# A change to a kernel

A Trainium2 kernel in raw Bass. Each change is traced through the code before it is run; then its result is given, and at the end why.

## The inputs

From the reference program:

~~~python
D_MODEL = 1024
BATCH = 1
SEQ = 1024
DEPTH = 1
MEM_LEN = 256
RMS_EPS = 1e-5
SSM_HEADS = 8
SSM_HEAD_DIM = 64
SSM_WIDTH = SSM_HEADS * SSM_HEAD_DIM
SSM_STATE = 128
SSM_GROUPS = 2
CONV_WIDTH = 4
CHUNK = 128
CONV_CH = SSM_WIDTH + 2 * SSM_GROUPS * SSM_STATE
ATTN_HEADS = 8
KV_HEADS = 2
Q_PER_KV = ATTN_HEADS // KV_HEADS
HEAD_DIM = 64
ATTN_WIDTH = ATTN_HEADS * HEAD_DIM
KV_WIDTH = KV_HEADS * HEAD_DIM
WINDOW = 128
BLOCK = WINDOW
QKV_COLS = ATTN_WIDTH + 2 * KV_WIDTH
MIX_WIDTH = SSM_WIDTH + ATTN_WIDTH
IN_COLS = SSM_WIDTH + CONV_CH + SSM_HEADS + QKV_COLS
REL_BUCKETS = 32
REL_MAX_DIST = 128
CROSS_HEADS = 4
CROSS_HEAD_DIM = 128
CROSS_WIDTH = CROSS_HEADS * CROSS_HEAD_DIM
N_EXPERTS = 32
TOP_K = 4
D_FF = D_MODEL
SWIGLU_ALPHA = 1.702
SWIGLU_LIMIT = 7.0
MOE_BLOCK = 128
kernel_name = "hybrid_ssd_swa_sink_t5_memxattn_moe"
_drawn_inputs = setup_inputs
def setup_inputs(seed: int = 0) -> dict:
    key = jax.random.key(seed)
    ks = iter(jax.random.split(key, 40))
    L = DEPTH
    f32 = jnp.float32
    def nrm(shape, scale):
        return jax.random.normal(next(ks), shape, f32) * scale
    def gain(shape):
        return 1.0 + nrm(shape, 0.05)
    dt0 = jnp.exp(jax.random.uniform(next(ks), (L, SSM_HEADS), f32)
                  * (math.log(0.1) - math.log(0.001)) + math.log(0.001))
    dt_bias = dt0 + jnp.log(-jnp.expm1(-dt0))
    a_log = jnp.log(jax.random.uniform(next(ks), (L, SSM_HEADS), f32, minval=1.0, maxval=16.0))
    return {
        "x": nrm((BATCH, SEQ, D_MODEL), 1.0),
        "mem": nrm((BATCH, MEM_LEN, D_MODEL), 1.0),
        "g_mix": gain((L, D_MODEL)),
        "w_in": nrm((L, D_MODEL, IN_COLS), D_MODEL ** -0.5),
        "b_qkv": nrm((L, QKV_COLS), 0.02),
        "conv_w": nrm((L, CONV_WIDTH, CONV_CH), CONV_WIDTH ** -0.5),
        "conv_b": nrm((L, CONV_CH), 0.02),
        "dt_bias": dt_bias,
        "a_log": a_log,
        "d_skip": gain((L, SSM_HEADS)),
        "g_ssm_out": gain((L, SSM_WIDTH)),
        "attn_sinks": nrm((L, ATTN_HEADS), 0.5),
        "rel_bias": nrm((REL_BUCKETS, ATTN_HEADS), 0.5),
        "w_out": nrm((L, MIX_WIDTH, D_MODEL), MIX_WIDTH ** -0.5),
        "b_out": nrm((L, D_MODEL), 0.02),
        "g_cross": gain((L, D_MODEL)),
        "g_mem": gain((L, D_MODEL)),
        "w_q_cross": nrm((L, D_MODEL, CROSS_WIDTH), D_MODEL ** -0.5),
        "w_kv_cross": nrm((L, D_MODEL, 2 * CROSS_WIDTH), D_MODEL ** -0.5),
        "w_o_cross": nrm((L, CROSS_WIDTH, D_MODEL), CROSS_WIDTH ** -0.5),
        "g_ffn": gain((L, D_MODEL)),
        "w_router": nrm((L, D_MODEL, N_EXPERTS), D_MODEL ** -0.5),
        "b_router": nrm((L, N_EXPERTS), 0.01),
        "w1": nrm((L, N_EXPERTS, D_MODEL, 2 * D_FF), D_MODEL ** -0.5),
        "b1": nrm((L, N_EXPERTS, 2 * D_FF), 0.01),
        "w2": nrm((L, N_EXPERTS, D_FF, D_MODEL), D_FF ** -0.5),
        "b2": nrm((L, N_EXPERTS, D_MODEL), 0.01),
        "g_final": gain((D_MODEL,)),
    }
def setup_inputs(seed=0):
    import zlib
    import numpy as np
    out = dict(_drawn_inputs(seed))
    spreads = {}
    factors = {'attn_sinks': 7.283, 'g_cross': 3.336, 'b1': 8.0, 'b2': 8.0}
    for name, (base, spread) in spreads.items():
        noise = np.random.default_rng([zlib.crc32(name.encode()), seed]).standard_normal(out[name].shape)
        drawn = base * np.exp(spread * noise) if base else spread * noise
        out[name] = jnp.asarray(drawn.astype(out[name].dtype))
    for name, factor in factors.items():
        out[name] = (out[name] * factor).astype(out[name].dtype)
    return out
~~~

## The kernel

This version passes the check below. Parts that the changes do not touch are left out, as marked.

~~~python
from contextlib import ExitStack
import math
import numpy as np
# ... lines 4 to 9 stand in the diff
ALU = mybir.AluOpType
ACT = mybir.ActivationFunctionType
AX_X = mybir.AxisListType.X
P = 128
D = 1024
SEQ = 1024
NT = SEQ // P
KD = D // P
# ... lines 18 to 20 left out
SH, SP_, SW = 8, 64, 512
# ... lines 22 to 29 left out
NE, TOPK = 32, 4
FF2 = 2048
ALPHA, LIMIT = 1.702, 7.0
PASS = 256
REGION = 1024
MAX_PASSES = NE + SEQ * TOPK // PASS
# ... lines 36 to 41 stand in the diff
        ctx.callback(self.give_back)
    def give_back(self):
        self.nc.clear_and_free_semaphores(list(self.made.values()))
        self.nc.all_engine_barrier()
    def __getitem__(self, name):
# ... lines 47 to 52 stand in the diff
    return ap.unsqueeze(1).to_broadcast([P, n, width])
def row_bcast(ap, n):
    return ap.partition_broadcast(P)
def rstd_of(pool, consts, out, mean_square, n, step, done, at):
    pool.tensor_tensor(out, mean_square, consts[:, 0, 0:n], ALU.add).then_inc(step, 1)
    pool.wait_ge(step, at)
    pool.tensor_tensor(out, out, consts[:, 1, 0:n], ALU.pow).then_inc(done, 1)
def mixer_stage(nc, a, h, scratch):
    with ExitStack() as ctx:
        sb = lambda n, s, d=F32: ctx.enter_context(nc.sbuf_tensor(n, s, d))
        s = Signals(nc, ctx, "mx")
        w_in = sb("w_in_sb", [P, KD, IN_COLS])
        w_out = sb("w_out_sb", [P, KD, D])
# ... lines 66 to 83 left out
        uT = sb("uT", [P, KD, P])
# ... lines 85 to 96 left out
        (draw, nabs, ex, w1p, rest, rw, lnw, dt, av, acs, nacs, ea, te, cd) = (d8[:, i, :] for i in range(14))
        stat = sb("stat", [P, 8])
        norm_c = sb("norm_c", [P, 2, 2])
        spare = sb("spare", [P, 2])
# ... lines 101 to 110 left out
        ps = [ctx.enter_context(nc.psum_tensor(f"mx_b{i}", [P, 512], F32)) for i in range(8)]
# ... lines 112 to 115 left out
        def _(sp):
# ... lines 117 to 125 left out
            for g in range(2):
                rows = w_out_d[SW + 256 * g:SW + 256 * (g + 1), :]
# ... lines 128 to 130 left out
        def _(pool):
# ... lines 132 to 141 left out
            def met():
                pool.tensor_tensor(spare[:, 1:2], norm_c[:, 0, 0:1], norm_c[:, 0, 0:1], ALU.add)
# ... lines 144 to 167 left out
        def _(act):
# ... lines 169 to 183 left out
            src = scratch["bias_rows"]
# ... lines 185 to 191 left out
            def met():
                act.activation(spare[:, 0:1], ident[:, 0:1], ACT.Copy)
# ... lines 194 to 359 left out
        def _(dve):
# ... lines 361 to 369 left out
            with dve.Fori(0, NT) as t:
# ... lines 371 to 390 left out
                dve.scalar_tensor_tensor(rest, w1p, -1.0, ex, ALU.add, ALU.subtract).then_inc(s["rest"], 1)
# ... lines 392 to 429 left out
                        dve.tensor_copy(cd[:, 0:4], ps[2][:, P - 1::P]).then_inc(s["last"], 1)
                        dve.tensor_copy(cd[:, 4:8], ps[3][:, P - 1::P]).then_inc(s["last"], 1)
# ... lines 432 to 463 left out
                dve.tensor_tensor(hd(xs[:, :]), hd(xs[:, :]), over_heads(d_skip, 8, SP_), ALU.mult).then_inc(s["skip"], 1)
                dve.wait_ge(s["yoff"], t + 1)
                dve.wait_ge(s["ea"], t + 1)
                dve.tensor_tensor(hd(y[:, :]), hd(ps[3][:, :]), over_heads(ea, 8, SP_), ALU.mult).then_inc(s["y0"], 1)
                dve.wait_ge(s["y0"], t + 1)
                dve.wait_ge(s["skip"], t + 1)
                dve.tensor_tensor(y[:, :], y[:, :], xs[:, :], ALU.add).then_inc(s["y1"], 1)
                dve.wait_ge(s["y1"], t + 1)
                dve.wait_ge(s["ydiag"], t + 1)
                dve.tensor_tensor(y[:, :], y[:, :], ps[2][:, :], ALU.add).then_inc(s["y2"], 1)
# ... lines 474 to 476 left out
                dve.tensor_tensor(hd(state[:, :]), hd(state[:, :]), over_heads(cd, 8, SP_), ALU.mult).then_inc(s["st_dec"], 1)
                dve.wait_ge(s["st_dec"], t + 1)
                dve.wait_ge(s["st_ps"], t + 1)
                dve.tensor_tensor(state[:, :], state[:, :], ps[0][:, :], ALU.add).then_inc(s["state"], 1)
                dve.wait_ge(s["rstd_g"], t + 1)
                dve.tensor_tensor(y2[:, :].rearrange("p (g n) -> p g n", g=2), y[:, :].rearrange("p (g n) -> p g n", g=2),
                                  over_heads(stat[:, 4:6], 2, 256), ALU.mult).then_inc(s["yn"], 1)
                dve.wait_ge(s["yT_ps"], t + 1)
                dve.tensor_tensor(catT[:, 0:4, :], ps[1][:, :].rearrange("p (c n) -> p c n", c=4),
                                  over_heads(g_ssm[:, :], 4, P), ALU.mult).then_inc(s["cat0"], 1)
                dve.wait_ge(s["mixed"], t + 1)
                dve.wait_ge(s["resid"], t + 1)
                for n in range(2):
                    hn = h[:, bass.ds(t, 1), 512 * n:512 * n + 512].rearrange("p a d -> p (a d)")
                    dve.tensor_tensor(hn, ps[6 + n][:, :], hn, ALU.add).then_inc(s["h1"], 1)
def cross_stage(nc, a, h, gates, plan_row, scratch):
    with ExitStack() as ctx:
        sb = lambda n, s, d=F32: ctx.enter_context(nc.sbuf_tensor(n, s, d))
        s = Signals(nc, ctx, "cx")
        w_kv = sb("w_kv_sb", [P, KD, 2 * XH * XD])
        w_q = sb("w_q_sb", [P, KD, XH * XD])
        w_o = sb("w_o_sb", [P, XH, D])
        w_r = sb("w_router_sb", [P, KD, NE])
        ident = sb("ident2", [P, P])
# ... lines 501 to 507 stand in the diff
        slots = sb("slots", [P, NT, TOPK], I32)
        zero_slots = sb("zero_slots", [P, NE * REGION // P, 2], I32)
        mem = sb("mem_rows", [P, 2, D])
        memT = sb("memT", [P, KD, MEM])
        kxT = sb("kxT", [P, XH, MEM])
        vx = sb("vx", [P, 2, XH * XD])
        stat = sb("stat2", [P, 12])
        norm_c = sb("norm_c2", [P, 2, 2])
        spare = sb("spare2", [P, 2])
        xn = sb("xn", [P, D])
        uT = sb("uT2", [P, KD, P])
# ... lines 519 to 524 left out
        rows = sb("moe_rows", [P, D])
# ... lines 526 to 539 left out
        (c_up, n_pass, n_cum, before, tmp, e_hot) = (pl[:, i, :] for i in range(6))
# ... lines 541 to 545 left out
        bias_all = sb("bias_all", [NE, FF2 + D])
        bias_parts = sb("bias_parts", [NE, 3, FF2 + D], BF16)
        ps = [ctx.enter_context(nc.psum_tensor(f"cx_b{i}", [P, 512], F32)) for i in range(8)]
        block = ctx.enter_context(nc.Block())
        c4 = lambda ap: ap.rearrange("p (c n) -> p c n", c=4)
        tile_of = lambda t: h[:, bass.ds(t, 1), :].rearrange("p a d -> p (a d)")
        @block.sync
        def _(sp):
            sp.dma_start(ident[:, :], a["c_ident"]).then_inc(s["consts"], 16)
            sp.dma_start(upper[:, :], a["c_upper"]).then_inc(s["consts"], 16)
            sp.dma_start(mem[:, :, :], a["mem"][0].rearrange("(m p) d -> p m d", p=P)).then_inc(s["mem"], 16)
            sp.dma_start(w_kv[:, :, :], a["w_kv_cross"][0].rearrange("(k p) n -> p k n", p=P)).then_inc(s["w_kv"], 16)
# ... lines 558 to 566 stand in the diff
            sp.wait_ge(s["bias_parts"], 5)
            sp.dma_start(scratch["bias_parts"].rearrange("e j n -> e (j n)"), bias_parts[:, :, :].rearrange("e j n -> e (j n)")).then_inc(s["parts_out"], 16)
            with sp.Fori(0, NT) as t:
                sp.wait_ge(s["rows"], t + 1)
                sp.dma_start(scratch["rows"][bass.ds(t * P, P), :], rows[:, :]).then_inc(s["rows_out"], 16)
            sp.wait_ge(s["rows_out"], 16 * NT)
            sp.wait_ge(s["parts_out"], 16)
            sp.wait_ge(s["plan"], 4)
            sp.dma_start(scratch["plan"], plan[0:MAX_PASSES + 1, :]).then_inc(s["plan_out"], 16)
            sp.wait_ge(s["plan_out"], 16)
            sp.dma_start(plan_row[0:1, :], scratch["plan"].rearrange("(a p) c -> a (p c)", a=1)).then_inc(s["plan_in"], 16)
            sp.wait_ge(s["plan_in"], 16)
        @block.gpsimd
        def _(pool):
# ... lines 581 to 585 left out
            pool.iota(iota_e[:, :], [[1, NE]], base=0, channel_multiplier=0, allow_small_or_imprecise_dtypes=True).then_inc(s["setup"], 1)
# ... lines 587 to 592 left out
            pool.dma_start(scratch["slot_table"].rearrange("(p f) a -> p (f a)", p=P), zero_slots[:, :, :].rearrange("p f a -> p (f a)")).then_inc(s["table_clear"], 16)
# ... lines 594 to 607 left out
        def _(act):
            act.wait_ge(s["mem"], 16)
            for m in range(2):
                act.activation((xn, rows)[m][:, :], mem[:, m, :], ACT.Square, scale=1 / 32, accum_out=stat[:, m:m + 1]).then_inc(s["mem_ss"], 1)
            act.wait_ge(s["mem_rstd"], 1)
            for m in range(2):
                act.activation(mem[:, m, :], mem[:, m, :], ACT.Copy, scale=stat[:, 2 + m:3 + m]).then_inc(s["mem_n"], 1)
            act.wait_ge(s["kx_ps"], 1)
            for n in range(2):
                act.activation(kxT[:, 2 * n:2 * n + 2, :], ps[2 + n][:, :].rearrange("p (c n) -> p c n", c=2), ACT.Copy).then_inc(s["kxT"], 1)
            def met():
                act.activation(spare[:, 0:1], ident[:, 0:1], ACT.Copy)
            with act.Fori(0, NT) as t:
                act.wait_ge(s["uTr"], 2 * t)
                met()
                act.activation(xn[:, :], tile_of(t), ACT.Square, scale=1 / 32, accum_out=stat[:, 4:5]).then_inc(s["ss"], 1)
                act.wait_ge(s["rstd"], t + 1)
                met()
                act.activation(xn[:, :], tile_of(t), ACT.Copy, scale=stat[:, 5:6]).then_inc(s["xn"], 1)
                act.wait_ge(s["q_ps"], t + 1)
                act.activation(q_tok[:, :], ps[2][:, :], ACT.Copy).then_inc(s["q_tok"], 1)
                act.wait_ge(s["qT_ps"], t + 1)
                act.activation(qT[:, :, :], c4(ps[3][:, :]), ACT.Copy).then_inc(s["qT"], 1)
                act.wait_ge(s["negm"], t + 1)
                for j in range(XH):
                    act.activation(pr[:, j, :], ps[4 + j // 2][:, MEM * (j % 2):MEM * (j % 2) + MEM], ACT.Exp, scale=XD ** -0.5,
                                   bias=sm[:, 1, j:j + 1], accum_out=sm[:, 2, j:j + 1]).then_inc(s["pexp"], 1)
                act.wait_ge(s["pT_ps"], t + 1)
                act.activation(pT[:, 0, :, :], c4(ps[6][:, :]), ACT.Copy).then_inc(s["pT0"], 1)
                act.wait_ge(s["oT_ps"], t + 1)
                act.activation(oT[:, :, :], c4(ps[2][:, :]), ACT.Copy).then_inc(s["oT"], 1)
                act.wait_ge(s["h2"], 2 * t + 2)
# ... lines 640 to 648 stand in the diff
        def _(pe):
            pe.wait_ge(s["consts"], 32)
            pe.wait_ge(s["mem_n"], 2)
# ... lines 652 to 659 left out
            for j in range(XH):
                for k in range(KD):
                    m = pe.matmul(ps[2 + j // 2][:, MEM * (j % 2):MEM * (j % 2) + MEM], w_kv[:, k, XD * j:XD * j + XD], memT[:, k, :],
                                  start=k == 0, stop=k == KD - 1)
# ... lines 664 to 673 left out
            with pe.Fori(0, NT) as t:
                pe.wait_ge(s["xn"], t + 1)
                pe.wait_ge(s["uTr"], 2 * t)
# ... lines 677 to 679 left out
                pe.wait_ge(s["uT"], 2 * t + 2)
# ... lines 681 to 702 left out
                for j in range(XH):
                    for half in range(2):
                        m = pe.matmul(ps[2][:, P * j:P * j + P], vx[:, half, XD * j:XD * j + XD], pT[:, half, j, :],
                                      start=half == 0, stop=half == 1)
# ... lines 707 to 712 left out
                m.then_inc(s["o_ps"], 1)
                pe.wait_ge(s["rows"], t + 1)
                for k in range(KD):
# ... lines 716 to 722 stand in the diff
                pe.wait_ge(s["mask_b"], t + 1)
                pe.matmul(ps[6][:, 0:NE], before_b[:, :], mask_b[:, :], start=True, stop=True).then_inc(s["rank_ps"], 1)
                pe.matmul(ps[7][:, 0:NE], ones_b[:, :], mask_b[:, :], start=True, stop=True).then_inc(s["count_ps"], 1)
        @block.vector
        def _(dve):
# ... lines 728 to 734 stand in the diff
                                      over_heads(gains[:, 0, 4 * n:4 * n + 4], 4, P), ALU.mult).then_inc(s["memT"], 1)
            dve.wait_ge(s["vx_ps"], 1)
            for half in range(2):
                dve.tensor_copy(vx[:, half, :], ps[4 + half][:, :]).then_inc(s["vx"], 1)
            dve.wait_ge(s["bias_all"], 32)
            dve.tensor_copy(bias_parts[:, 0, :], bias_all[:, :]).then_inc(s["bias_parts"], 1)
            for j in range(1, 3):
                dve.wait_ge(s["bias_parts"], 2 * j - 1)
                dve.tensor_tensor(bias_all[:, :], bias_all[:, :], bias_parts[:, j - 1, :],
                                  ALU.subtract).then_inc(s["bias_parts"], 1)
# ... lines 745 to 751 stand in the diff
                dve.wait_ge(s["xnT"], t + 1)
                for n in range(2):
                    dve.tensor_tensor(uT[:, 4 * n:4 * n + 4, :], c4(ps[n][:, :]), over_heads(gains[:, 1, 4 * n:4 * n + 4], 4, P),
                                      ALU.mult).then_inc(s["uT"], 1)
# ... lines 756 to 764 left out
                dve.tensor_tensor(pr[:, :, :], pr[:, :, :], over_heads(sm[:, 3, :], 4, MEM), ALU.mult).then_inc(s["probs"], 1)
                dve.wait_ge(s["pT_ps"], t + 1)
                dve.tensor_copy(pT[:, 1, :, :], c4(ps[7][:, :])).then_inc(s["pT1"], 1)
                dve.wait_ge(s["o_ps"], t + 1)
# ... lines 769 to 778 stand in the diff
                met()
                dve.max(mx[:, :], lg[:, :]).then_inc(s["mx"], 1)
                dve.wait_ge(s["mx"], t + 1)
                dve.tensor_scalar(stat[:, 8:9], mx[:, 0:1], -1.0, None, ALU.mult).then_inc(s["neg1"], 1)
# ... lines 783 to 786 left out
                dve.tensor_tensor(hot[:, :, :], repeated(iota_e[:, :], TOPK, NE), over_heads(ixf[:, :], TOPK, NE),
                                  ALU.is_equal).then_inc(s["hot"], 1)
                dve.wait_ge(s["hot"], t + 1)
                dve.tensor_reduce(mask[:, :], hot[:, :, :].rearrange("p j e -> p e j"), AX_X, ALU.add).then_inc(s["mask"], 1)
# ... lines 791 to 793 left out
                dve.reciprocal(stat[:, 10:11], stat[:, 9:10]).then_inc(s["rge"], 1)
# ... lines 795 to 798 left out
                dve.tensor_tensor(rank[:, :], ps[6][:, 0:NE], carry[:, :], ALU.add).then_inc(s["rank"], 1)
                dve.wait_ge(s["rank"], t + 1)
                dve.wait_ge(s["count_ps"], t + 1)
                dve.tensor_tensor(carry[:, :], ps[7][:, 0:NE], carry[:, :], ALU.add).then_inc(s["carry"], 1)
                dve.tensor_tensor(picked[:, :, :], hot[:, :, :], repeated(rank[:, :], TOPK, NE), ALU.mult).then_inc(s["picked"], 1)
                dve.wait_ge(s["picked"], t + 1)
                dve.tensor_reduce(rank4[:, :], picked[:, :, :], AX_X, ALU.add).then_inc(s["rank4"], 1)
                dve.wait_ge(s["rank4"], t + 1)
                dve.scalar_tensor_tensor(slot_f[:, :], ixf[:, :], float(REGION), rank4[:, :], ALU.mult, ALU.add).then_inc(s["slot_f"], 1)
                dve.wait_ge(s["slot_f"], t + 1)
                dve.tensor_copy(slots[:, bass.ds(t, 1), :].rearrange("p a j -> p (a j)"), slot_f[:, :]).then_inc(s["slots"], 1)
# ... lines 810 to 826 left out
            then(dve.tensor_scalar(expert, expert, float(NE - 1), None, ALU.min))
            then(dve.tensor_scalar(e_hot, iota_e[:, :], expert, None, ALU.is_equal))
            then(dve.tensor_tensor(tmp, e_hot, carry[:, :], ALU.mult))
            then(dve.tensor_reduce(count, tmp, AX_X, ALU.add))
            then(dve.tensor_tensor(nth, iota_i[:, :], first, ALU.subtract))
            then(dve.tensor_scalar(nth, nth, float(REGION // PASS - 1), 0.0, ALU.min, ALU.max))
            then(dve.scalar_tensor_tensor(rem, nth, -float(PASS), count, ALU.mult, ALU.add))
            then(dve.tensor_scalar(base, expert, float(REGION), None, ALU.mult))
            then(dve.scalar_tensor_tensor(base, nth, float(PASS), base, ALU.mult, ALU.add))
# ... lines 836 to 838 left out
            dve.tensor_copy(plan[:, 3:4], n_cum[:, NE - 1:NE]).then_inc(s["plan"], 1)
def expert_stage(nc, a, plan_row, scratch):
# ... lines 841 to 861 stand in the diff
        ps_u = ctx.enter_context(nc.psum_tensor("ex_u", [P, 4, P], F32))
        ps_y = [[ctx.enter_context(nc.psum_tensor(f"ex_y{b}{n}", [P, 512], F32)) for n in range(2)] for b in range(2)]
# ... lines 864 to 916 stand in the diff
                pool.wait_ge(s["out_idx"], 16 * i + 16)
                pool.wait_ge(s["y_left"], 2 * i + 2)
                met()
# ... lines 920 to 963 stand in the diff
                for c in range(FCH):
                    hidden(i, c, nb)
# ... lines 966 to 1053 stand in the diff
        s = Signals(nc, ctx, "cb")
        got = [sb(f"expert_rows{i}", [P, TOPK, D]) for i in range(3)]
        junk = sb("junk", [P, D])
        res = [sb(f"result{i}", [P, D]) for i in range(2)]
        g_fin = sb("g_final_sb", [P, D])
        stat = sb("stat4", [P, 2 * NT])
# ... lines 1060 to 1070 left out
        def _(dve):
            for t in range(NT):
                dve.wait_ge(s[f"got{t % 3}"], 16 * (t // 3 + 1))
                for j in range(TOPK):
                    if j:
                        dve.wait_ge(s["summed"], TOPK * t + j)
                    dve.scalar_tensor_tensor(h[:, t, :], got[t % 3][:, j, :], gates[:, t, j:j + 1], h[:, t, :],
                                             ALU.mult, ALU.add).then_inc(s["summed"], 1)
                dve.wait_ge(s["rstd"], t + 1)
                dve.wait_ge(s["g_fin"], 16)
                if t >= 2:
                    dve.wait_ge(s[f"stored{t % 2}"], 16 * (t // 2))
# ... lines 1083 to 1085 left out
        def _(act):
            for t in range(NT):
                act.wait_ge(s["summed"], TOPK * t + TOPK)
                act.activation(junk[:, :], h[:, t, :], ACT.Square, scale=1 / 32, accum_out=stat[:, 2 * t:2 * t + 1]).then_inc(s["ss"], 1)
        @block.sync
        def _(sp):
            sp.dma_start(g_fin[:, :], a["g_final"].partition_broadcast(P)).then_inc(s["g_fin"], 16)
            def load(t):
                sp.dma_start(got[t % 3][:, :, :], scratch["y"][TOPK * P * t:TOPK * P * (t + 1), :].rearrange(
                    "(p j) d -> p j d", j=TOPK)).then_inc(s[f"got{t % 3}"], 16)
# ... lines 1096 to 1105 left out
def build_program(nc, a, out):
    with ExitStack() as ctx:
        sb = lambda n, s, d=F32: ctx.enter_context(nc.sbuf_tensor(n, s, d))
# ... lines 1109 to 1112 left out
        scratch = {
# ... lines 1114 to 1151 left out
~~~

## The check

Each version is built for the chip and then run in the instruction-level simulator with its race detector on. The run must end, and the outputs must be finite and agree with the reference within bounds. A version can fail by a data race, a semaphore race, a deadlock, NaN or inf, wrong values, a read of memory that it has not written, or a refusal by the build. The simulator fills memory that was never written with NaN and refuses most reads of bytes that still belong to an earlier tile.

## Change 1, to the kernel above

~~~diff
--- before.py
+++ after.py
@@ -4,6 +4,7 @@
 import concourse.bass as bass
 from concourse import mybir
 F32 = mybir.dt.float32
+F32R = mybir.dt.float32r
 BF16 = mybir.dt.bfloat16
 I32 = mybir.dt.int32
 U32 = mybir.dt.uint32
@@ -36,6 +37,7 @@
 FCH = 4
 FW = FF2 // FCH
 GK = FW // 2 // P
+RING = 3
 class Signals:
     def __init__(self, nc, ctx, stage):
         self.nc, self.stage, self.made = nc, stage, {}
@@ -47,6 +49,8 @@
         if name not in self.made:
             self.made[name] = self.nc.alloc_semaphore(f"{self.stage}_{name}")
         return self.made[name]
+def is_first(i):
+    return isinstance(i, int) and i == 0
 def over_heads(ap, n, width):
     return ap.unsqueeze(2).to_broadcast([P, n, width])
 def repeated(ap, n, width):
@@ -501,7 +505,8 @@
         upper = sb("upper2", [P, P])
         before_b = sb("before_b", [P, P], BF16)
         ones_b = sb("ones_b", [P, P], BF16)
-        gains = sb("gains", [P, 3, KD])
+        gains = sb("gains", [P, 2, KD])
+        g_ffn = sb("g_ffn_sb", [P, D])
         b_r = sb("b_router_sb", [P, NE])
         iota_e = sb("iota_e", [P, NE])
         entry = sb("slot_entries", [P, NT, TOPK, 2], I32)
@@ -558,9 +563,10 @@
             sp.dma_start(w_q[:, :, :], a["w_q_cross"][0].rearrange("(k p) n -> p k n", p=P)).then_inc(s["w_q"], 16)
             sp.dma_start(w_o[:, :, :], a["w_o_cross"][0].rearrange("(k p) n -> p k n", p=P)).then_inc(s["w_o"], 16)
             with nc.allow_non_contiguous_dma("gains on partitions"):
-                for i, n in enumerate(["g_mem", "g_cross", "g_ffn"]):
+                for i, n in enumerate(["g_mem", "g_cross"]):
                     sp.dma_start(gains[:, i, :], a[n].rearrange("a (k p) -> p (a k)", p=P)).then_inc(s["gains"], 16)
                 sp.dma_start(w_r[:, :, :], a["w_router"][0].rearrange("(k p) n -> p k n", p=P)).then_inc(s["w_r"], 16)
+            sp.dma_start(g_ffn[:, :], a["g_ffn"][0, :].partition_broadcast(P)).then_inc(s["w_r"], 16)
             sp.dma_start(b_r[:, :], a["b_router"][0, :].partition_broadcast(P)).then_inc(s["w_r"], 16)
             sp.dma_start(bias_all[:, 0:FF2], a["b1"][0]).then_inc(s["bias_all"], 16)
             sp.dma_start(bias_all[:, FF2:], a["b2"][0]).then_inc(s["bias_all"], 16)
@@ -640,9 +646,6 @@
                 act.wait_ge(s["rows_out"], 16 * t)
                 met()
                 act.activation(rows[:, :], tile_of(t), ACT.Square, scale=1 / 32, accum_out=stat[:, 6:7]).then_inc(s["ss2"], 1)
-                act.wait_ge(s["rstd2"], t + 1)
-                met()
-                act.activation(rows[:, :], tile_of(t), ACT.Copy, scale=stat[:, 7:8]).then_inc(s["rows"], 1)
                 act.wait_ge(s["neg1"], t + 1)
                 act.activation(ge[:, :], mx[:, 0:TOPK], ACT.Exp, bias=stat[:, 8:9], accum_out=stat[:, 9:10]).then_inc(s["ge"], 1)
         @block.tensor
@@ -716,7 +719,7 @@
                     m = pe.transpose(ps[k // 4][:, P * (k % 4):P * (k % 4) + P], rows[:, P * k:P * k + P], ident[:, :])
                 m.then_inc(s["rowsT"], 1)
                 pe.wait_ge(s["uTr"], 2 * t + 2)
-                pe.wait_ge(s["w_r"], 32)
+                pe.wait_ge(s["w_r"], 48)
                 for k in range(KD):
                     m = pe.matmul(ps[3][:, 0:NE], uT[:, k, :], w_r[:, k, :], start=k == 0, stop=k == KD - 1)
                 m.then_inc(s["lg_ps"], 1)
@@ -728,7 +731,7 @@
             dve.wait_ge(s["consts"], 32)
             dve.tensor_tensor(before_b[:, :], upper[:, :], ident[:, :], ALU.subtract).then_inc(s["before"], 1)
             dve.wait_ge(s["memT_ps"], 1)
-            dve.wait_ge(s["gains"], 48)
+            dve.wait_ge(s["gains"], 32)
             for m in range(2):
                 for n in range(2):
                     dve.tensor_tensor(memT[:, 4 * n:4 * n + 4, P * m:P * m + P], c4(ps[2 * m + n][:, :]),
@@ -745,7 +748,7 @@
                 dve.wait_ge(s["bias_parts"], 2 * j)
                 dve.tensor_copy(bias_parts[:, j, :], bias_all[:, :]).then_inc(s["bias_parts"], 1)
             dve.wait_ge(s["setup"], 11)
-            dve.wait_ge(s["w_r"], 32)
+            dve.wait_ge(s["w_r"], 48)
             def met():
                 dve.memset(spare[:, 1:2], 0.0)
             with dve.Fori(0, NT) as t:
@@ -769,10 +772,11 @@
                 for n in range(2):
                     hn = h[:, bass.ds(t, 1), 512 * n:512 * n + 512].rearrange("p a d -> p (a d)")
                     dve.tensor_tensor(hn, ps[4 + n][:, :], hn, ALU.add).then_inc(s["h2"], 1)
+                dve.wait_ge(s["rstd2"], t + 1)
+                dve.scalar_tensor_tensor(rows[:, :], tile_of(t), stat[:, 7:8], g_ffn[:, :], ALU.mult, ALU.mult).then_inc(s["rows"], 1)
                 dve.wait_ge(s["rowsT"], t + 1)
                 for n in range(2):
-                    dve.tensor_tensor(uT[:, 4 * n:4 * n + 4, :], c4(ps[n][:, :]), over_heads(gains[:, 2, 4 * n:4 * n + 4], 4, P),
-                                      ALU.mult).then_inc(s["uTr"], 1)
+                    dve.tensor_copy(uT[:, 4 * n:4 * n + 4, :], c4(ps[n][:, :])).then_inc(s["uTr"], 1)
                 dve.wait_ge(s["lg_ps"], t + 1)
                 dve.tensor_tensor(lg[:, :], ps[3][:, 0:NE], b_r[:, :], ALU.add).then_inc(s["lg"], 1)
                 dve.wait_ge(s["lg"], t + 1)
@@ -841,21 +845,21 @@
     with ExitStack() as ctx:
         sb = lambda n, s, d=F32: ctx.enter_context(nc.sbuf_tensor(n, s, d))
         s = Signals(nc, ctx, "ex")
-        w1 = sb("w1_sb", [P, FCH, KD, FW])
-        w2 = sb("w2_sb", [P, FCH, GK, D])
+        raw = sb("raw_pieces", [P, RING, KD // 2 * FW])
+        w1 = sb("w1_parts", [P, 2, 2, KD, FW], F32R)
+        w2 = sb("w2_parts", [P, 2, 2, GK, D], F32R)
         ident = sb("ident3", [P, P])
-        g_ffn = sb("g_ffn_sb", [P, KD])
         bias3 = sb("bias3", [3, FF2 + D], BF16)
         ones3 = sb("ones3", [3, P], BF16)
         idx = sb("row_index", [P, 2, 2], I32)
         out_idx = sb("out_index", [P, 2, 2], I32)
         spare = sb("spare3", [P, 2])
         got = sb("gathered", [P, 2, D])
-        uT = sb("uT3", [P, 2, KD, P])
+        uT = sb("uT3", [P, 2, 2, KD, P], F32R)
         glu = sb("glu", [P, 2, FW // 2])
         sig = sb("sig", [P, 2, FW // 2])
         lin = sb("lin", [P, 2, FW // 2])
-        actT = sb("actT", [P, 2, GK, P])
+        actT = sb("actT", [P, 2, 2, GK, P], F32R)
         y = sb("y_rows", [P, 2, D])
         ps_h = [ctx.enter_context(nc.psum_tensor(f"ex_h{b}", [P, FW], F32)) for b in range(2)]
         ps_g = ctx.enter_context(nc.psum_tensor("ex_g", [P, 2, GK, P], F32))
@@ -864,53 +868,79 @@
         block = ctx.enter_context(nc.Block())
         w1_v = a["w1"][0].rearrange("e (k p) f -> e p k f", p=P)
         w2_v = a["w2"][0].rearrange("e (c k p) d -> e p c k d", k=GK, p=P)
+        pieces = [("w1", 0, 0), ("w1", 0, 1)]
+        for c in range(1, FCH):
+            pieces += [("w1", c, 0), ("w1", c, 1), ("w2", c - 1, 0)]
+        pieces += [("w2", FCH - 1, 0)]
+        NQ = len(pieces)
+        place = {piece: q for q, piece in enumerate(pieces)}
+        def split_count(i, *piece):
+            return i * NQ + (place[piece] + 1)
+        def slots_at(first_slot):
+            return scratch["slot_table"][bass.ds(first_slot, PASS), :].rearrange("(b p) a -> p b a", p=P)
         def passes(eng):
             return eng.value_load(plan_row[0:1, 3:4], min_val=1, max_val=MAX_PASSES)
-        def slots_at(first_slot):
-            return scratch["slot_table"][bass.ds(first_slot, PASS), :].rearrange("(b p) a -> p b a", p=P)
         def plan_of(eng, i, what, most):
             return eng.value_load(plan_row[0:1, bass.ds(i * 4 + what, 1)], min_val=0, max_val=most)
+        def each_pass(eng, n, body):
+            body(0)
+            with eng.Fori(1, n) as i:
+                body(i)
+        def by_blocks(eng, body):
+            def choose(i):
+                two = plan_of(eng, i, 2, 1)
+                with eng.If(two > 0):
+                    body(i, 2)
+                with eng.Else():
+                    body(i, 1)
+            return choose
         @block.sync
         def _(sp):
+            def load(i, e, q):
+                kind, c, half = pieces[q]
+                if q >= RING or not is_first(i):
+                    sp.wait_ge(s["split"], i * NQ + (q - RING + 1))
+                if kind == "w1":
+                    src = w1_v[bass.ds(e, 1), :, 4 * half:4 * half + 4, FW * c:FW * c + FW].rearrange("a p k f -> (a p) k f")
+                else:
+                    src = w2_v[bass.ds(e, 1), :, c, :, :].rearrange("a p k d -> (a p) k d")
+                sp.dma_start(raw[:, q % RING, :].rearrange("p (k f) -> p k f", f=src.shape[-1]), src).then_inc(s[f"raw_{q % RING}"], 16)
+            def body(i):
+                e = plan_of(sp, i, 0, NE - 1)
+                for q in range(NQ):
+                    load(i, e, q)
             sp.dma_start(ident[:, :], a["c_ident"]).then_inc(s["consts"], 16)
-            with nc.allow_non_contiguous_dma("gains on partitions"):
-                sp.dma_start(g_ffn[:, :], a["g_ffn"].rearrange("a (k p) -> p (a k)", p=P)).then_inc(s["consts"], 16)
             n = passes(sp)
-            with sp.Fori(0, n) as i:
-                e = plan_of(sp, i, 0, NE - 1)
-                for c in range(FCH):
-                    if c == FCH - 1:
-                        sp.wait_ge(s["bias_used"], i)
-                        sp.dma_start(bias3[:, :], scratch["bias_parts"][bass.ds(e, 1), :, :].rearrange("a j n -> (a j) n")).then_inc(s["bias3"], 16)
-                    sp.wait_ge(s[f"done_{c}"] if c < FCH - 1 else s["bias_used"], i)
-                    sp.dma_start(w1[:, c, :, :], w1_v[bass.ds(e, 1), :, :, FW * c:FW * c + FW].rearrange("a p k f -> (a p) k f")).then_inc(s[f"w1_{c}"], 16)
-                    sp.dma_start(w2[:, c, :, :], w2_v[bass.ds(e, 1), :, c, :, :].rearrange("a p k d -> (a p) k d")).then_inc(s[f"w2_{c}"], 16)
+            each_pass(sp, n, body)
+            e = plan_of(sp, n, 0, NE - 1)
+            for q in range(2):
+                load(n, e, q)
         @block.gpsimd
         def _(pool):
-            pool.memset(ones3[:, :], 1.0).then_inc(s["ones3"], 1)
+            pool.memset(ones3[:, :], 1.0).then_inc(s["cleared"], 1)
+            pool.memset(spare[:, :], 0.0).then_inc(s["cleared"], 1)
+            pool.memset(y[:, :, :], 0.0).then_inc(s["cleared"], 1)
+            pool.wait_ge(s["cleared"], 3)
             def met():
                 pool.tensor_tensor(spare[:, 0:1], spare[:, 1:2], spare[:, 1:2], ALU.add).then_inc(s["met"], 1)
-            pool.memset(spare[:, :], 0.0).then_inc(s["ones3"], 1)
-            pool.wait_ge(s["ones3"], 2)
-            n = passes(pool)
             def gather(i, mets):
                 first_slot = plan_of(pool, i, 1, NE * REGION - PASS)
-                pool.wait_ge(s["uT_ps"], 4 * i)
+                if not is_first(i):
+                    pool.wait_ge(s["uT_ps"], 4 * i)
                 with nc.allow_non_contiguous_dma("256 row numbers"):
                     pool.dma_start(idx[:, :, :], slots_at(first_slot)).then_inc(s["idx"], 16)
-                if mets is not None:
+                if not is_first(i):
                     pool.wait_ge(s["met"], mets)
                 pool.wait_ge(s["idx"], 16 * i + 16)
                 met()
                 for b in range(2):
                     pool.indirect_dma_start(got[:, b, :], None, scratch["rows"],
                                             bass.IndirectOffsetOnAxis(ap=idx[:, b, 0:1], axis=0)).then_inc(s["got"], 16)
-            pool.memset(y[:, :, :], 0.0).then_inc(s["ones3"], 1)
-            gather(0, None)
-            with pool.Fori(0, n) as i:
+            def body(i):
                 gather(i + 1, 2 * i + 1)
                 first_slot = plan_of(pool, i, 1, NE * REGION - PASS)
-                pool.wait_ge(s["stored"], 32 * i)
+                if not is_first(i):
+                    pool.wait_ge(s["stored"], 32 * i)
                 with nc.allow_non_contiguous_dma("256 row numbers"):
                     pool.dma_start(out_idx[:, :, :], slots_at(first_slot)).then_inc(s["out_idx"], 16)
                 pool.wait_ge(s["met"], 2 * i + 2)
@@ -920,44 +950,51 @@
                 for b in range(2):
                     pool.indirect_dma_start(scratch["y"], bass.IndirectOffsetOnAxis(ap=out_idx[:, b, 1:2], axis=0), y[:, b, :], None,
                                             bounds_check=SEQ * TOPK - 1, oob_is_err=False).then_inc(s["stored"], 16)
+            gather(0, None)
+            n = passes(pool)
+            each_pass(pool, n, body)
             pool.wait_ge(s["stored"], 32 * n)
         @block.tensor
         def _(pe):
+            def product(ps, lhsT, rhs, start):
+                pe.matmul(ps, lhsT[0], rhs[0], start=start, stop=False)
+                pe.matmul(ps, lhsT[0], rhs[1], start=False, stop=False)
+                pe.matmul(ps, lhsT[1], rhs[0], start=False, stop=False)
             def row_transposes(i, r):
                 if r == 0:
                     pe.wait_ge(s["got"], 32 * i + 32)
-                pe.wait_ge(s["uT"], 4 * i + r)
+                if r or not is_first(i):
+                    pe.wait_ge(s["uT"], 4 * i + r)
                 for k in range(4):
                     m = pe.transpose(ps_u[:, k, :], got[:, r // 2, P * (4 * (r % 2) + k):P * (4 * (r % 2) + k) + P], ident[:, :])
                 m.then_inc(s["uT_ps"], 1)
             def hidden(i, c, nb):
-                pe.wait_ge(s[f"w1_{c}"], 16 * i + 16)
-                if c == 0:
-                    pe.wait_ge(s["uT"], 4 * i + 4)
-                    pe.wait_ge(s["bias3"], 16 * i + 16)
                 for b in range(nb):
+                    if c == 0:
+                        pe.wait_ge(s["uT"], 4 * i + 2 * b + 2)
                     for k in range(KD):
-                        pe.matmul(ps_h[b][:, :], uT[:, b, k, :], w1[:, c, k, :], start=k == 0, stop=False)
+                        if b == 0 and k % 4 == 0:
+                            pe.wait_ge(s["split"], split_count(i, "w1", c, k // 4))
+                        product(ps_h[b][:, :], [uT[:, j, b, k, :] for j in range(2)], [w1[:, c % 2, j, k, :] for j in range(2)], k == 0)
+                    if b == 0 and c == 0:
+                        pe.wait_ge(s["bias3"], 16 * i + 16)
                     m = pe.matmul(ps_h[b][:, :], ones3[:, :], bias3[:, FW * c:FW * c + FW], start=False, stop=True)
                     m.then_inc(s["h"], 1 if nb == 2 else 2)
-            def out(i, c, b, n, last):
-                for k in range(GK):
-                    m = pe.matmul(ps_y[b][n][:, :], actT[:, b, k, :], w2[:, c, k, 512 * n:512 * n + 512],
-                                  start=c == 0 and k == 0, stop=False)
-                if c == FCH - 1:
-                    m = pe.matmul(ps_y[b][n][:, :], ones3[:, :], bias3[:, FF2 + 512 * n:FF2 + 512 * n + 512], start=False, stop=True)
-                    if last:
-                        m.then_inc(s["bias_used"], 1)
-                elif last:
-                    m.then_inc(s[f"done_{c}"], 1)
-            def step_out(i, c, nb, between=None):
-                pe.wait_ge(s["actT"], 4 * i + c + 1)
-                pe.wait_ge(s[f"w2_{c}"], 16 * i + 16)
-                if c == 0:
+            def out(i, c, nb, between=None):
+                pe.wait_ge(s["actT"], 4 * i + (c + 1))
+                pe.wait_ge(s["split"], split_count(i, "w2", c, 0))
+                if c == 0 and not is_first(i):
                     pe.wait_ge(s["y_left"], 2 * i)
                 for n in range(2):
                     for b in range(nb):
-                        out(i, c, b, n, last=(n, b) == (1, nb - 1))
+                        for k in range(GK):
+                            cols = slice(512 * n, 512 * n + 512)
+                            product(ps_y[b][n][:, :], [actT[:, j, b, k, :] for j in range(2)], [w2[:, c % 2, j, k, cols] for j in range(2)],
+                                    c == 0 and k == 0)
+                        if c == FCH - 1:
+                            m = pe.matmul(ps_y[b][n][:, :], ones3[:, :], bias3[:, FF2 + 512 * n:FF2 + 512 * n + 512], start=False, stop=True)
+                            if (n, b) == (1, nb - 1):
+                                m.then_inc(s["out"], 1)
                     if n == 0 and between:
                         between()
             def body(i, nb):
@@ -966,88 +1003,142 @@
                     if c == FCH - 1:
                         row_transposes(i + 1, 0)
                     if c:
-                        step_out(i, c - 1, nb)
+                        out(i, c - 1, nb)
                     if c == FCH - 1:
                         row_transposes(i + 1, 1)
-                    pe.wait_ge(s["act"], 8 * i + 2 * c + 2)
+                    pe.wait_ge(s["act"], 8 * i + (2 * c + 2))
                     for b in range(nb):
                         for k in range(GK):
                             m = pe.transpose(ps_g[:, b, k, :], lin[:, b, P * k:P * k + P], ident[:, :])
                     m.then_inc(s["gT"], 1)
                 row_transposes(i + 1, 2)
-                step_out(i, FCH - 1, nb, lambda: row_transposes(i + 1, 3))
-            pe.wait_ge(s["consts"], 32)
-            pe.wait_ge(s["ones3"], 2)
+                out(i, FCH - 1, nb, lambda: row_transposes(i + 1, 3))
+            pe.wait_ge(s["consts"], 16)
+            pe.wait_ge(s["cleared"], 3)
             for r in range(4):
                 row_transposes(0, r)
-            n = passes(pe)
-            with pe.Fori(0, n) as i:
-                two = plan_of(pe, i, 2, 1)
-                with pe.If(two > 0):
-                    body(i, 2)
-                with pe.Else():
-                    body(i, 1)
+            each_pass(pe, passes(pe), by_blocks(pe, body))
         @block.scalar
         def _(act):
+            def bias_in(i):
+                act.dma_start(bias3[:, :], scratch["bias_parts"][bass.ds(plan_of(act, i, 0, NE - 1), 1), :, :].rearrange(
+                    "a j n -> (a j) n")).then_inc(s["bias3"], 16)
+            def rounded(i, *piece):
+                kind, c, half = piece
+                q = place[piece]
+                act.wait_ge(s[f"raw_{q % RING}"], 16 * (NQ // RING) * i + 16 * (q // RING + 1))
+                if kind == "w1":
+                    if c >= 2 or not is_first(i):
+                        act.wait_ge(s["h"], 8 * i + (2 * c - 2))
+                    dst = w1[:, c % 2, 0, 4 * half:4 * half + 4, :].rearrange("p k f -> p (k f)")
+                else:
+                    if c >= 2 or not is_first(i):
+                        act.wait_ge(s["gT"], 4 * i + c)
+                    dst = w2[:, c % 2, 0, :, :].rearrange("p k f -> p (k f)")
+                act.activation(dst, raw[:, q % RING, :], ACT.Copy).then_inc(s["rounded"], 1)
+            def rows_rounded(i, r):
+                act.wait_ge(s["uT_ps"], 4 * i + (r + 1))
+                k = 4 * (r % 2)
+                act.activation(uT[:, 0, r // 2, k:k + 4, :].rearrange("p k n -> p (k n)"), ps_u[:, :, :].rearrange("p k n -> p (k n)"),
+                               ACT.Copy).then_inc(s["uT_rounded"], 1)
             def body(i, nb):
                 for c in range(FCH):
+                    if c < FCH - 1:
+                        rounded(i, "w1", c + 1, 0)
+                        rounded(i, "w1", c + 1, 1)
+                    else:
+                        rounded(i, "w2", c, 0)
+                        rounded(i + 1, "w1", 0, 0)
                     for b in range(nb):
-                        act.wait_ge(s["glu"], 8 * i + 2 * c + (b + 1 if nb == 2 else 2))
+                        act.wait_ge(s["glu"], 8 * i + (2 * c + (b + 1 if nb == 2 else 2)))
                         act.activation(sig[:, b, :], glu[:, b, :], ACT.Sigmoid, scale=ALPHA).then_inc(s["sig"], 1 if nb == 2 else 2)
-                    act.wait_ge(s["gT"], 4 * i + c + 1)
-                    act.activation(actT[:, 0:nb, :, :].rearrange("p b k n -> p (b k n)"),
-                                   ps_g[:, 0:nb, :, :].rearrange("p b k n -> p (b k n)"), ACT.Copy).then_inc(s["actT"], 1)
-                act.wait_ge(s["bias_used"], i + 1)
-                act.wait_ge(s["stored"], 32 * i)
+                    if c < FCH - 1:
+                        rounded(i, "w2", c, 0)
+                    else:
+                        rows_rounded(i + 1, 0)
+                        rows_rounded(i + 1, 1)
+                    act.wait_ge(s["gT"], 4 * i + (c + 1))
+                    act.activation(actT[:, 0, 0:nb, :, :].rearrange("p b k n -> p (b k n)"),
+                                   ps_g[:, 0:nb, :, :].rearrange("p b k n -> p (b k n)"), ACT.Copy).then_inc(s["actT_rounded"], 1)
+                rows_rounded(i + 1, 2)
+                rows_rounded(i + 1, 3)
+                rounded(i + 1, "w1", 0, 1)
+                act.wait_ge(s["out"], i + 1)
+                if not is_first(i):
+                    act.wait_ge(s["stored"], 32 * i)
                 for b in range(nb):
                     m = act.activation(y[:, b, 0:512], ps_y[b][0][:, :], ACT.Copy)
                 m.then_inc(s["y_left"], 1)
-            act.wait_ge(s["ones3"], 3)
+                bias_in(i + 1)
+            act.wait_ge(s["cleared"], 3)
+            bias_in(0)
+            rounded(0, "w1", 0, 0)
+            rounded(0, "w1", 0, 1)
+            for r in range(4):
+                rows_rounded(0, r)
             n = passes(act)
-            with act.Fori(0, n) as i:
-                two = plan_of(act, i, 2, 1)
-                with act.If(two > 0):
-                    body(i, 2)
-                with act.Else():
-                    body(i, 1)
+            each_pass(act, n, by_blocks(act, body))
         @block.vector
         def _(dve):
-            def rows_out(i, r):
-                dve.wait_ge(s["uT_ps"], 4 * i + r + 1)
+            def rest(i, *piece):
+                kind, c, half = piece
+                q = place[piece]
+                dve.wait_ge(s["rounded"], split_count(i, *piece))
+                if kind == "w1":
+                    part = [w1[:, c % 2, j, 4 * half:4 * half + 4, :].rearrange("p k f -> p (k f)") for j in range(2)]
+                else:
+                    part = [w2[:, c % 2, j, :, :].rearrange("p k f -> p (k f)") for j in range(2)]
+                dve.tensor_tensor(part[1], raw[:, q % RING, :], part[0].bitcast(F32), ALU.subtract).then_inc(s["split"], 1)
+            def rows_rest(i, r):
+                dve.wait_ge(s["uT_rounded"], 4 * i + (r + 1))
                 k = 4 * (r % 2)
-                dve.tensor_tensor(uT[:, r // 2, k:k + 4, :], ps_u[:, :, :], over_heads(g_ffn[:, k:k + 4], 4, P),
-                                  ALU.mult).then_inc(s["uT"], 1)
+                dve.tensor_tensor(uT[:, 1, r // 2, k:k + 4, :], ps_u[:, :, :], uT[:, 0, r // 2, k:k + 4, :].bitcast(F32),
+                                  ALU.subtract).then_inc(s["uT"], 1)
+            def gated(i, c, b, nb):
+                inc = 1 if nb == 2 else 2
+                at = 8 * i + (2 * c + (b + 1 if nb == 2 else 2))
+                dve.wait_ge(s["h"], at)
+                dve.tensor_scalar(glu[:, b, :], ps_h[b][:, 0::2], LIMIT, None, ALU.min).then_inc(s["glu"], inc)
+                dve.tensor_scalar(lin[:, b, :], ps_h[b][:, 1::2], LIMIT, -LIMIT, ALU.min, ALU.max).then_inc(s["lin"], inc)
+                dve.wait_ge(s["lin"], at)
+                dve.scalar_tensor_tensor(lin[:, b, :], lin[:, b, :], 1.0, glu[:, b, :], ALU.add, ALU.mult).then_inc(s["lin_glu"], inc)
+                dve.wait_ge(s["lin_glu"], at)
+                dve.wait_ge(s["sig"], at)
+                dve.tensor_tensor(lin[:, b, :], lin[:, b, :], sig[:, b, :], ALU.mult).then_inc(s["act"], inc)
             def body(i, nb):
-                inc = 1 if nb == 2 else 2
                 for c in range(FCH):
+                    if c < FCH - 1:
+                        rest(i, "w1", c + 1, 0)
+                        rest(i, "w1", c + 1, 1)
+                    else:
+                        rest(i, "w2", c, 0)
+                        rest(i + 1, "w1", 0, 0)
                     for b in range(nb):
-                        at = 8 * i + 2 * c + (b + 1 if nb == 2 else 2)
-                        dve.wait_ge(s["h"], at)
-                        dve.tensor_scalar(glu[:, b, :], ps_h[b][:, 0::2], LIMIT, None, ALU.min).then_inc(s["glu"], inc)
-                        dve.tensor_scalar(lin[:, b, :], ps_h[b][:, 1::2], LIMIT, -LIMIT, ALU.min, ALU.max).then_inc(s["lin"], inc)
-                        dve.wait_ge(s["lin"], at)
-                        dve.scalar_tensor_tensor(lin[:, b, :], lin[:, b, :], 1.0, glu[:, b, :], ALU.add, ALU.mult).then_inc(s["lin_glu"], inc)
-                        dve.wait_ge(s["lin_glu"], at)
-                        dve.wait_ge(s["sig"], at)
-                        dve.tensor_tensor(lin[:, b, :], lin[:, b, :], sig[:, b, :], ALU.mult).then_inc(s["act"], inc)
-                for r in range(4):
-                    rows_out(i + 1, r)
-                dve.wait_ge(s["bias_used"], i + 1)
-                dve.wait_ge(s["stored"], 32 * i)
+                        gated(i, c, b, nb)
+                    if c < FCH - 1:
+                        rest(i, "w2", c, 0)
+                    else:
+                        rows_rest(i + 1, 0)
+                        rows_rest(i + 1, 1)
+                    dve.wait_ge(s["actT_rounded"], 4 * i + (c + 1))
+                    dve.tensor_tensor(actT[:, 1, 0:nb, :, :].rearrange("p b k n -> p (b k n)"), ps_g[:, 0:nb, :, :].rearrange("p b k n -> p (b k n)"),
+                                      actT[:, 0, 0:nb, :, :].rearrange("p b k n -> p (b k n)").bitcast(F32), ALU.subtract).then_inc(s["actT"], 1)
+                rows_rest(i + 1, 2)
+                rows_rest(i + 1, 3)
+                rest(i + 1, "w1", 0, 1)
+                dve.wait_ge(s["out"], i + 1)
+                if not is_first(i):
+                    dve.wait_ge(s["stored"], 32 * i)
                 for b in range(nb):
                     m = dve.tensor_copy(y[:, b, 512:D], ps_y[b][1][:, :])
                 m.then_inc(s["y_left"], 1)
-            dve.wait_ge(s["consts"], 32)
-            dve.wait_ge(s["ones3"], 3)
+            dve.wait_ge(s["cleared"], 3)
+            rest(0, "w1", 0, 0)
+            rest(0, "w1", 0, 1)
             for r in range(4):
-                rows_out(0, r)
+                rows_rest(0, r)
             n = passes(dve)
-            with dve.Fori(0, n) as i:
-                two = plan_of(dve, i, 2, 1)
-                with dve.If(two > 0):
-                    body(i, 2)
-                with dve.Else():
-                    body(i, 1)
+            each_pass(dve, n, by_blocks(dve, body))
 def combine_stage(nc, a, h, gates, scratch, out):
     with ExitStack() as ctx:
         sb = lambda n, s, d=F32: ctx.enter_context(nc.sbuf_tensor(n, s, d))
~~~

### Trace

1. Diff in order.
 - Constants: `F32R`, `RING = 3`, `is_first`.
 - Cross stage: `gains` shrinks to two vectors, `g_ffn` [P, D] is added, and `w_r` now collects three DMAs (48). ACT's `rows` Copy is removed; DVE writes `rows` with both scalings, and `uT` becomes a plain copy.
 - Expert stage buffers: a `raw` ring, two-part `w1`, `w2`, `uT`, `actT` in F32R, `w1` and `w2` double buffered by `c % 2`.
 - SP loads 12 pieces a pass; pool's first trip is peeled; PE runs three products per matmul; ACT rounds and loads `bias3`; DVE subtracts.
 - Semaphores: `raw_0..2`, `rounded`, `split`, `uT_rounded`, `actT_rounded`, `out`, `cleared`, `bias3`.

2. Cross-stage counts. `gains` gets 2 DMAs = 32, and DVE waits 32. `w_r` gets weights, `g_ffn`, `b_r` = 48, and both waiters ask 48. `g_ffn` is therefore landed before the DVE loop reads it.

3. `rows` ownership. ACT's Square writes `rows` as junk and increments `ss2`; `rstd2`, which depends on that statistic, is awaited by DVE before its write. The rows DMA and PE wait `rows >= t + 1`. The next Square waits `h2 >= 2t + 2`, where DVE has already passed `rowsT` of the previous trip, and `rows_out >= 16 * t`. The removed ACT wait on `rstd2` guarded only the removed Copy; the following Exp has its own `neg1` wait.

4. Space, expert stage, bytes per partition: raw 24576, w1 65536, w2 32768, ident 512, bias3 6144, ones3 256, index and spare 40, got 8192, uT 16384, glu/sig/lin 6144, actT 4096, y 8192: 172840. With h 32768, gates 128 and plan_row 784 (49 rows of 4 words) this is 206520, against about 212,800. The four omitted allocation lines in `build_program` are not visible; the named persistent tensors fit, with about 6,300 bytes left. Cross stage adds about 4 KiB to roughly 190 KiB. PSUM: 2 + 1 + 1 + 4 = 8 banks.

5. Ring. NQ = 12: w1 0 halves q0, q1; w1 1 q2, q3; w2 0 q4; w1 2 q5, q6; w2 1 q7; w1 3 q8, q9; w2 2 q10; w2 3 q11. Load q waits `split >= 12i + q - 2`, exactly when piece q-3 is subtracted. For i = 1, q = 0 that is 10, piece 9 in slot 0. ACT waits `raw_0 >= 64 * i + 16 * (q // 3 + 1)`: four loads of 16 per pass per slot. Only one load per slot is in flight, so partial DMA increments cannot mix.

6. Do ACT and DVE treat pieces in that order? Prologue 0, 1; c=0 gives 2, 3, 4; c=1 gives 5, 6, 7; c=2 gives 8, 9, 10; c=3 gives 11, 12; the tail gives 13. DVE lists the same. The counts match `split_count`.

7. Overwrite of parts. w1 c waits `h >= 8i + 2c - 2`, the end of hidden(c-2). For c=0 of pass 1 that is 6, hidden(0, 2). w2 c waits `gT >= 4i + c`; PE issues out(c-2) before that transpose, and matmuls complete in program order as the Trainium skill's TensorE page states. For c=1 of pass 1, gT 5 follows out(0, 3). Both closed.

8. PSUM. `ps_u`: ACT reads, then DVE after `uT_rounded`, then PE after `uT`. `ps_g`: ACT, then DVE after `actT_rounded`; the next transposes follow out(), which waited `actT`. `ps_h`: PE waits `act >= 8i + 2c + 2` before hidden(c+1). `ps_y`: `y_left >= 2i`. No two engines share a bank unordered.

9. Could c=3 lock up? PE: hidden 3, rows 0, out 2, rows 1 waiting `uT >= 4i + 5`. DVE reaches rows_rest 0 after gated 3, which needs `h` and `sig`, both available. ACT waits rows 1, then `gT`; PE supplies each. Rows 2 needs `uT` 4i+6, already given; rows 3 inside out(3) needs rows_rest 2, which DVE does after `actT`. Loads of q12, q13 come from the next SP body or from its tail. No cycle.

10. Operands. ACT and DVE write F32R into SBUF, read back via `bitcast(F32)`; each subtraction takes at most one PSUM input. Both matmul operands are F32R. All start flags are on k == 0 of the first product only. The dropped second-by-second product is tiny, so values should stay close.

11. What is outstanding after the last pass? Pool's gather(n) is awaited by PE through `got`, and its `idx` by pool. SP's two extra loads are awaited by ACT's rounded(n, ...). Pool ends with `stored >= 32 * n`. Then `bias_in(i + 1)`: with i = n-1 it issues DMA number n+1 on `bias3`, bringing it to 16n + 16. The only waiter is PE's `pe.wait_ge(s["bias3"], 16 * i + 16)` in hidden, whose last value is 16n. hidden(n) never runs.

12. Is that DMA closed elsewhere? It is ACT's last act in the block, after `y_left`. No DVE, SP or pool line waits for it. An engine barrier at block end does not order the arrival of this DMA, which ACT issues; the Trainium skill's DMA page gives the completion semaphore as the ordering a kernel has. `give_back` then runs `clear_and_free_semaphores(list(self.made.values()))`, which includes `ex_bias3`. Its 16 increments are not ordered with that clear. Pool's final scatter may give the DMA time to land, but time is not an order. This holds for every n, including n = 1.

13. Does the late write also hit combine's buffers? Combine's listed tensors take about 65.6 KB (49152 + 4096 + 8192 + 4096 + 64). `bias3` lies about 123 KB past the stage's start, if allocation runs upward in listed order. An overlap is unlikely, so the semaphore is the exposed object.

14. Weighing. Ring, parts, PSUM and order all close. The single open item is the unawaited final `bias3` DMA against the clear of its semaphore. It is present on every schedule if the detector orders by waits, and harmless only if the block end drains DMAs. The forecast is a semaphore race at the end of the expert stage.

Verdict before the run: it fails with a semaphore race (chance of passing: 24 in 100).

### Result

The version failed with a semaphore race.

~~~text
SemaphoreRace: Pool (I-4137) clears semaphore 114:ex_bias3 from 528 to 0 but is not ordered after these increments of it, which may then land after it:
  Activation (I-3563) (incremented it to 528)
~~~

## Trying a fix

Steps 11 and 12 found this: Activation's I-3563 is the last `bias_in(i + 1)`, and 528 = 16 * 33 gives n = 32. Pool's I-4137 clears `ex_bias3` unordered with it. ACT, which issues the DMA and holds `n`, must await 16 * n + 16 before the block ends.

~~~diff
--- before.py
+++ after.py
@@ -1079,4 +1079,5 @@
             n = passes(act)
             each_pass(act, n, by_blocks(act, body))
+            act.wait_ge(s["bias3"], 16 * n + 16)
         @block.vector
         def _(dve):
~~~

The prologue and n passes issue n + 1 DMAs on `bias3`, so the wait asks exactly the final count and cannot block. ACT then reaches the block end after the last increment, and the clear follows. The loads of pass n and its gather already have waiters, as does the final scatter. The remaining risk is a second fault hidden by this one, such as wrong values or a race in the combine stage. Chance of passing: 87 in 100.

The patched version ran through, but was refused by a rule of the check.

~~~text
negative_wait: it waits on a semaphore against a negative constant, or a register that may be negative, for which a chip waits for ever: leave such a wait out: ['SP_tmp_1544', 'SP_tmp_1552']
~~~

### A second try, on top of the first

The race is gone: the first cause held, and a fault that it hid now shows. The message names two SP registers, each a wait count that may be negative. The counted SP waits of the expert stage are `i * NQ + (q - RING + 1)`. At q = 0 and 1 the constant is -2 and -1, so the two registers are likely these, in the `Fori` body or in `load(n, e, q)`. The true values start at 12 - 2 = 10, since `i` and `n` are at least 1; the check does not derive that bound. Change 1's `load` set this off. This repair gives these waits non-negative constants. Issuing the next pass's two pieces as q = 12 and 13 of pass i makes them 12i + 10 and 12i + 11 and removes the tail. ACT's `8 * i + (2 * c - 2)` at c = 0 gets only `i + 1` or a constant and is not named.

~~~diff
--- before.py
+++ after.py
@@ -898,5 +898,5 @@
         def _(sp):
             def load(i, e, q):
-                kind, c, half = pieces[q]
+                kind, c, half = pieces[q % NQ]
                 if q >= RING or not is_first(i):
                     sp.wait_ge(s["split"], i * NQ + (q - RING + 1))
@@ -908,12 +908,15 @@
             def body(i):
                 e = plan_of(sp, i, 0, NE - 1)
-                for q in range(NQ):
+                for q in range(2, NQ):
+                    load(i, e, q)
+                e = plan_of(sp, i + 1, 0, NE - 1)
+                for q in range(NQ, NQ + 2):
                     load(i, e, q)
             sp.dma_start(ident[:, :], a["c_ident"]).then_inc(s["consts"], 16)
             n = passes(sp)
+            e = plan_of(sp, 0, 0, NE - 1)
+            for q in range(2):
+                load(0, e, q)
             each_pass(sp, n, body)
-            e = plan_of(sp, n, 0, NE - 1)
-            for q in range(2):
-                load(n, e, q)
         @block.gpsimd
         def _(pool):
~~~

The loads keep their order, slots and true wait counts: NQ = 12 is a multiple of RING, so q = 12 and 13 use slots 0 and 1. The lowest constant left in a loop is 0, at q = 2. Row `i + 1` of the plan exists, as ACT already reads it. The new risk is one more register load per SP body. The run had already ended with its values, so a pass is likely. Chance of passing: 90 in 100.

The patched version passed the check.

The passing run confirms both halves: the race stays gone and no SP wait is refused, though the patched version was not run on a chip. ACT's final wait cures the race. The SP hunks shift the loads to q = 12 and 13 without changing their true wait counts, so they only satisfy the check. Only together with the first did they run. "must await" in the first try is too strong: PE could hold `n` and wait too.

## Why change 1 failed

A semaphore may be cleared only when each of its earlier increments is ordered before the clear; the first message shows this. The Trainium skill's DMA page adds that only the full completion count shows that a DMA has landed. Before change 1, SP issued one `bias3` load per pass and PE awaited each, so none was left over.

The refusal has its own rule: a wait count held in a register must be provably not negative. Old SP waits used plain `i`. Change 1 subtracts from `i * NQ`, and of the four such waits, in the loop and in `load(n, e, q)`, the two of the tail are likely the named ones. Their true counts were never negative while `n` is at least 1, so the chip would not have hung on them.

For the race a chip is exposed. By the DMA page's rule this HWDGE transfer over 3 rows likely runs on 3 engines, whose increments follow their data. A late one would leave a nonzero count in a freed semaphore, and late data would land in released SBUF. Whether the timing ever allows it was not run.

The trace in hindsight. The forecast was right. Step 11 decided it by counting the loads against the last wait, and step 12 added the clear in `give_back`.

The steps that carry the case, 11 and 12, hold. Step 5 gave the true count 10 for i = 1, q = 0, but did not ask whether the count `i * NQ + (q - RING + 1)` shows as non-negative to the check. That was the second refusal, hidden by the race.

Step 4's remark about the omitted `build_program` lines and its "roughly 190 KiB" for the cross stage rested on lines left out, and step 13 on an assumed allocation order. The result settles step 14's doubt: the block end does not order this DMA before the clear in the checker.

To carry over. When a loop prefetches for the next trip, count the DMAs issued against the largest value any engine waits for. A last prefetch from SP or ACT that nothing uses must either not be issued or be awaited before its semaphore is cleared and its buffer released. Write a wait count held in a register in a form that the check can bound at zero or above, for example with a constant part that is not negative.
